# A change to a kernel

A Trainium2 kernel in raw Bass. Each change is traced through the code before it is run; then its result is given, and at the end why.

## The inputs

From the reference program:

~~~python
D_MODEL = 1024
BATCH = 1
SEQ = 256
DEPTH = 2
GRID_W = 64
CTX_LEN = 256
N_MIXERS = 3
MIX_CONV = 0
MIX_ATTN = 1
MIX_MLSTM = 2
NORM_EPS = 1e-6
FFN_HIDDEN = 2816
CONV_WIDTH = 3
ATTN_HEAD_DIM = 128
ATTN_Q_HEADS = D_MODEL // ATTN_HEAD_DIM
ATTN_KV_HEADS = 2
ATTN_GROUP = ATTN_Q_HEADS // ATTN_KV_HEADS
ATTN_Q_DIM = ATTN_Q_HEADS * ATTN_HEAD_DIM
ATTN_KV_DIM = ATTN_KV_HEADS * ATTN_HEAD_DIM
ATTN_QKV_DIM = ATTN_Q_DIM + 2 * ATTN_KV_DIM
Q_BLOCK = 128
ROPE_THETA = 10000.0
MLSTM_HEADS = 4
MLSTM_DV = D_MODEL // MLSTM_HEADS
MLSTM_DK = MLSTM_DV // 2
MLSTM_CHUNK = 64
MLSTM_KD = MLSTM_HEADS * MLSTM_DK
MLSTM_N_GATES = 4 * MLSTM_HEADS
MLSTM_KVG_DIM = MLSTM_KD + D_MODEL + MLSTM_N_GATES
MLSTM_IN_DIM = MLSTM_KVG_DIM + MLSTM_KD + D_MODEL
N_MEM = 256
D_MIX = D_MODEL
SB_HEADS = 8
SB_HEAD_DIM = (D_MIX // 2) // SB_HEADS
SB_WIDTH = SB_HEADS * SB_HEAD_DIM
SB_BLOCK = 128
RET_HEADS = 4
RET_HEAD_DIM = (D_MIX // 2) // RET_HEADS
RET_WIDTH = RET_HEADS * RET_HEAD_DIM
def setup_inputs(seed=0):
    out = dict(first_inputs(seed))
    for name, value in second_inputs(seed + 1).items():
        if name != "x":
            out[name + "_2"] = value
    return out
def setup_inputs(seed=0):
    import zlib
    import numpy as np
    out = dict(_drawn_inputs(seed))
    spreads = {}
    factors = {'attn_q_g': 6.551,
     'attn_k_g': 6.704,
     'mix_norm_2': 3.548,
     'sb_norm_2': 4.801,
     'ret_norm_2': 5.603,
     'xa_norm_2': 8.0,
     'mem_norm_2': 7.642,
     'peer_norm_2': 8.139,
     'final_norm_2': 32.161}
    for name, (base, spread) in spreads.items():
        noise = np.random.default_rng([zlib.crc32(name.encode()), seed]).standard_normal(out[name].shape)
        drawn = base * np.exp(spread * noise) if base else spread * noise
        out[name] = jnp.asarray(drawn.astype(out[name].dtype))
    for name, factor in factors.items():
        out[name] = (out[name] * factor).astype(out[name].dtype)
    return out
~~~

## The kernel

This version passes the check below. Parts that the changes do not touch are left out, as marked.

~~~python
from contextlib import ExitStack, contextmanager
import numpy as np
P = 128
D = 1024
KD = D // P
TOK = 256
F = 2816
KF = F // P
SLOTS = 4
MOD_UNITS = 144
MOD_TILE = [3, 0, 4, 5, 1, 6, 2, 7]
MOD_BY_PE, MOD_BY_DVE = (1, 4, 6), (0, 2, 3, 5, 7)
EARLY = 2 * KD
LATE_PAIRS = (MOD_UNITS - EARLY) // 2
JUNK = 5
# ... lines 16 to 27 left out
PH, PK, NK = 8, 16, 128
SPAN = 384
CTX, LAT = slice(0, TOK), slice(TOK, 2 * TOK)
ROUTING, SPREAD, TRIP = NK // 4, 4, 12
GROUPS = TOK // SPREAD
TRIPS, TRIP_GROUPS = (NK - ROUTING) // TRIP, TRIP * 2 // 3
SPREAD_BEHIND = (1, 2, 3, 4, 6, 7, 8, 9)
# ... lines 35 to 56 left out
class Tally:
    def __init__(self, name):
        self.name, self.n, self.loops = name, 0, []
    def at(self, n):
        value = n
        for reg, per in self.loops:
            value = reg * per + value
        return value
    def next(self, k=1):
        self.n += k
        return self.at(self.n)
    def value(self, ahead=0):
        return self.at(self.n + ahead)
@contextmanager
def repeat(eng, trips, tallies, per):
    start = {t.name: t.n for t in tallies}
    with eng.Fori(0, trips) as i:
        for t in tallies:
            if per.get(t.name):
                t.loops.append((i, per[t.name]))
        yield i
        went = {t.name: t.n - start[t.name] for t in tallies if t.n != start[t.name]}
        wanted = {name: per.get(name) for name in went}
        assert went == wanted, (went, wanted)
    for t in tallies:
        if per.get(t.name):
            t.loops.pop()
            t.n = start[t.name] + trips * per[t.name]
def two_blocks(nc, io):
# ... lines 86 to 90 left out
    with ctx:
# ... lines 92 to 115 left out
        room = (nc.sbuf_usable_end - region) // 4
        class Area:
            def __init__(self, start, cols):
                self.at, self.end = start, start + cols
            def take(self, name, cols, dt=f32, **dims):
                start, self.at = self.at, self.at + cols
                assert self.at <= self.end, (name, self.at - self.end)
                tile = nc.alloc_sbuf_tensor_at(name, [P, cols], dt, offset=region + 4 * start)[:, :]
                if dims:
                    (k, n), = dims.items()
                    tile = tile.rearrange(f"p ({k} t) -> p {k} t", **{k: n})
                return tile
        HOT, H2, ACTS, AHEAD = 7 * SPREAD * P, KD * TOK, 8 * TOK, 8
        hot_area = Area(0, HOT)
        h2_area = Area(HOT + AHEAD, 2 * H2)
# ... lines 131 to 137 stand in the diff
        acts_in = acts_area.take("acts_in", 4 * TOK, b=4)
        late_raw = h2_area.take("late_raw", 4 * UNIT)
        h2_area = Area(HOT + AHEAD, 2 * H2)
        area = arena()
        x1 = area.take("x1", KD * 512, k=KD)
# ... lines 143 to 146 left out
        up_at = area.at - arena_at
# ... lines 148 to 157 left out
        h3_hi = arena(2 * KD * 512 + AHEAD).take("h3_hi", KD * TOK, f32r, k=KD)
        h3_lo = arena(3 * KD * 512 + AHEAD).take("h3_lo", KD * TOK, f32r, k=KD)
        up3_hi = arena(up_at + AHEAD).take("up3_hi", HALF * TOK, f32r, k=HALF)
        up3_lo = arena(up_at + HALF * 512 + AHEAD).take("up3_lo", HALF * TOK, f32r, k=HALF)
# ... lines 162 to 165 left out
        mod_junk = area.take("mod_junk", JUNK * UNIT)
# ... lines 167 to 170 left out
        area.at += AHEAD
# ... lines 172 to 178 left out
        area.at += AHEAD
        mixed_hi = area.take("mixed_hi", KD * TOK, f32r, k=KD)
        mixed_lo = area.take("mixed_lo", KD * TOK, f32r, k=KD)
        area.at += 2 * 512 - AHEAD
        base = area.at - arena_at
# ... lines 184 to 189 left out
        z_at = area.at - arena_at
# ... lines 191 to 199 left out
        mem_hi = Area(acts_at, ACTS).take("mem_hi", KD * TOK, f32r, k=KD)
        mem_lo = Area(0, HOT).take("mem_lo", KD * TOK, f32r, k=KD)
# ... lines 202 to 205 left out
        area.at += AHEAD
# ... lines 207 to 220 left out
        area.at += 2 * TOK
        choice = area.take("choice", 3 * TOK, a=3)
        weight_of = arena().take("weight_of", NK * TOK, j=NK)
        y_rows = arena(4096).take("y_rows", 2 * D, s=2)
        rows_out = arena(2048).take("rows_out", 2 * D, s=2)
        gain_rows = arena(6144).take("gain_rows", D)
        square_rows = arena(7168).take("square_rows", 4 * 512, n=4)
# ... lines 228 to 233 stand in the diff
        hot_gated = hot_area_rows.take("hot_gated", 4 * SPREAD * P, f32r)\
            .rearrange("p (b q a n) -> p b q a n", b=2, a=2, q=SPREAD)
        weighed = hot_area.take("weighed", 2 * TOK, b=2)
        weighed_hi = hot_area.take("weighed_hi", 2 * TOK, f32r, b=2)
        weighed_lo = hot_area.take("weighed_lo", 2 * TOK, f32r, b=2)
        cond_rows = Area(0, HOT).take("cond_rows", 2 * D, s=2)
        cond_row = Area(acts_at, ACTS).take("cond_row", 2 * D)[0:1, :]
# ... lines 241 to 243 left out
        probs = hot[:, 0:1024].rearrange("p (b n) -> p b n", b=2)
        probs_t = hot[:, 1024:2048].rearrange("p (b n) -> p b n", b=2)
        with_sin = hot[:, 2048:3072].rearrange("p (b g t) -> p b g t", b=2, g=2)
        turn_q = hot[:, 3072:3072 + P]
        inverse_tile = hot[:, 3072:3072 + TOK]
        inverse_cos, inverse_sin = hot[:, 2048:2048 + TOK], hot[:, 2048 + TOK:2048 + 2 * TOK]
        swapped = hot[:, 2560:2560 + 2 * TOK].rearrange("p (b t) -> p b t", b=2)
        q_heads = qk[:, 0:4, :].rearrange("p c (g t) -> p (c g) t", g=2)
        q_squares = qk_squares[:, 0:4, :].rearrange("p c (g t) -> p (c g) t", g=2)
        def const(name):
            c = CONSTS.index(name) * P
            return consts[:, c:c + P]
        def mix_const(name):
            c = MIX_CONSTS.index(name) * P
            return tables_m[:, c:c + P]
        after = P * len(MIX_CONSTS)
# ... lines 260 to 264 left out
        ps = [ps_pairs[n // 2][:, n % 2 * 512:(n % 2 + 1) * 512] for n in range(8)]
        sum_row = late_junk[0:1, 0:512]
        def in_pairs(columns):
            return columns.rearrange("p (a t) -> p t a", a=2)
        def pairs_of(bank):
            return bank.rearrange("p (t a) -> p t a", a=2)
        def by_halves(tile):
            return tile.rearrange("p (a t) -> p a t", a=2)
        def unpaired(bank):
            return bank.rearrange("p (t a) -> p a t", a=2)
# ... lines 275 to 295 left out
        unit_used = sem("unit_used")
        for name in [
            "mod_used_pe",
            "mod_used_dve",
            "late_full0", "late_full1",
            "late_used",
# ... lines 302 to 316 left out
            "evacuated",
            "head_summed", "head_rooted", "head_inverted", "head_scaled", "head_normed", "head_turned", "head_ready",
            "score_ready", "max_ready", "exp_ready", "prob_ready", "flipped", "flip_copied", "pv_ready", "o_copied",
            "z_ready", "z_copied", "soft_ready", "stick_in", "stick_summed", "stick_arg", "stick_exp", "broken", "broken_o",
            "ret_scored", "ret_decayed", "ret_o",
            "mixed_ready", "mean_ready", "centred",
# ... lines 323 to 329 stand in the diff
            sem(name)
        S = sems
        def tallies():
            return {n: Tally(n) for n in S}
        block = ctx.enter_context(nc.Block())
        @block.sync
        def _(sp):
            unit = Tally("unit_used")
            def issue(src, cols=UNIT):
                n = unit.n
                if n >= SLOTS:
                    sp.wait_ge(S["low_ready"], unit.value(1 - SLOTS))
                sp.dma_start(raw[:, n % SLOTS * UNIT:n % SLOTS * UNIT + cols], src).then_inc(raw_full[n % SLOTS], 16)
                unit.next()
            def stream(src, count, first=0):
# ... lines 345 to 349 left out
                if trips:
                    with repeat(sp, trips, [unit], {"unit_used": 8}) as i:
# ... lines 352 to 355 left out
            def stream_down(src, half):
                with repeat(sp, KD // 4, [unit], {"unit_used": 8}) as i:
# ... lines 358 to 370 left out
            by_pe, by_dve = Tally("mod_used_pe"), Tally("mod_used_dve")
            by_dve.n = JUNK + len(MOD_BY_DVE)
            for s in range(8):
                if s in MOD_BY_PE:
                    sp.wait_ge(S["mod_used_pe"], by_pe.next())
                else:
                    sp.wait_ge(S["mod_used_dve"], by_dve.next())
# ... lines 378 to 393 left out
            spilled, weighted = [Tally("spilled0"), Tally("spilled1")], Tally("weighted")
            for layer in range(LAYERS):
# ... lines 396 to 405 left out
                def acts_load(pair, slot, stored=1):
                    if stored:
                        sp.wait_ge(S[f"spilled{slot}"], spilled[slot].next(16 * stored))
# ... lines 409 to 413 left out
                sp.wait_ge(S["weighted"], weighted.next(2))
                acts_load(2, 0, 0)
                with repeat(sp, NK // 4 - 2, [unit, *spilled], {"unit_used": 4, "spilled0": 16, "spilled1": 16}) as i:
# ... lines 417 to 420 left out
                sp.wait_ge(S["weighted"], weighted.next(NK - 6))
                weighted.next(4)
                acts_load(PAIRS - 1, 1, 0)
            assert unit.n == UNITS
# ... lines 425 to 433 left out
        def _(pool):
            T = tallies()
            all_t = list(T.values())
# ... lines 437 to 446 left out
            for layer in range(LAYERS):
                pool.wait_ge(S["low_ready"], T["high_ready"].value())
# ... lines 449 to 458 left out
        def _(pe):
            T = tallies()
            all_t = list(T.values())
            unit = T["unit_used"]
            def take():
                slot = unit.n % SLOTS
                pe.wait_ge(S["low_ready"], unit.next())
                return [part[:, slot * UNIT:(slot + 1) * UNIT] for part in (high, low)]
# ... lines 467 to 498 left out
            def wait(name, k=1):
                pe.wait_ge(S[name], T[name].next(k))
# ... lines 501 to 503 left out
            def norm_sums(sq, cols, gathered=True, alone=True):
                def add(k):
# ... lines 506 to 572 left out
            def down_tiles(cols):
                def hidden_tile(k):
                    if k in (0, HALF - 1):
                        pe.wait_ge(S["product_ready"], T["product_ready"].value(2 - (k == 0)))
# ... lines 577 to 599 left out
            def out_tiles(rhs, n, ready=None, gained=False, begun=None):
                for o in range(KD):
# ... lines 602 to 605 left out
                    if gained and o >= 2:
                        pe.wait_ge(S["split"], T["split"].value(o - 1))
# ... lines 608 to 625 left out
            def to_sbuf(n, rhs, t, fresh=False, rows=0, between=None, ready=None, woven=False):
                if T["evacuated"].n:
                    pe.wait_ge(S["evacuated"], T["evacuated"].value(-rows))
# ... lines 629 to 641 left out
            def rows_to_sbuf(lhs, cols, token_tiles, between=None, bank=0):
                if T["evacuated"].n and bank == 0:
                    pe.wait_ge(S["evacuated"], T["evacuated"].value())
# ... lines 645 to 729 left out
            for k in range(KD):
                if k < 2:
                    pe.wait_ge(S["product_ready"], T["product_ready"].value(1 + k))
# ... lines 733 to 806 left out
            def layer_sums():
                wait("gathered")
                pe.wait_ge(S["squared"], T["squared"].value())
# ... lines 810 to 814 left out
            for layer in range(LAYERS):
# ... lines 816 to 831 left out
                pe.wait_ge(S["evacuated"], T["evacuated"].value())
                kept = T["evacuated"].n
# ... lines 834 to 837 left out
                def keys_kept(c):
                    pe.wait_ge(S["evacuated"], T["evacuated"].at(kept + c + 1))
# ... lines 840 to 927 left out
                pe.wait_ge(S["evacuated"], T["evacuated"].value(-2))
# ... lines 929 to 940 left out
                pe.wait_ge(S["evacuated"], T["evacuated"].value())
# ... lines 942 to 947 left out
                pe.wait_ge(S["evacuated"], T["evacuated"].value())
# ... lines 949 to 970 left out
                    mm.then_inc(unit_used, 1)
                    if u == 0:
                        norm_scale(whole, alone=False)
                T["evacuated"].next(24)
                T["split"].next(16)
# ... lines 976 to 981 stand in the diff
                    for q in range(SPREAD):
                        out = pairs_of(ps[2 + g % 2 * 2 + q // 2][:, q % 2 * TOK:(q % 2 + 1) * TOK])
                        mm = pe.matmul(out, hot_rows[:, 1 + g % 2, q, :], hot_gated[:, g % 2, q].rearrange("p a n -> p n a"),
                                       start=True, stop=True)
                    mm.then_inc(S["spread"], 1)
                with repeat(pe, ROUTING // 4, all_t, {"unit_used": 4, "gelu_done": 4}):
                    for e in range(4):
                        hidden(e)
                wait("choice_ready")
                for a in (2, 0, 1):
# ... lines 992 to 1001 stand in the diff
                    wait("weighted")
                    w = take()
                    for s in range(2):
                        for half in range(2):
                            mm = paired3(ps[4 + 2 * s + half][:, :],
                                         [part[:, b, s * P:(s + 1) * P] for part in (weighed_hi, weighed_lo)],
                                         [part[:, half * 512:(half + 1) * 512] for part in w], first, last,
                                         skip_group_check=True)
                            if last and (layer == LAYERS - 1 or (s, half) == (0, 1)):
                                mm.then_inc(S["rows_done"], 1)
# ... lines 1012 to 1015 left out
                with repeat(pe, NK // 4 - 2, all_t, {"unit_used": 4, "weighted": 4}):
# ... lines 1017 to 1019 left out
                if layer == LAYERS - 1:
                    for s in range(2):
                        for k in range(KD):
                            pe.matmul(ps[4 + 2 * s + k // 4][:, k % 4 * P:(k % 4 + 1) * P], x2[:, k, s * P:(s + 1) * P], ident,
                                      start=False, stop=False, skip_group_check=True)
# ... lines 1025 to 1031 left out
                wait("rows_copied", 2)
                for k in range(KD):
                    flip_rows(0, k)
                wait("rows_copied")
                for k in range(KD):
                    if k == KD // 2:
                        wait("row_copied")
                    mm = flip_rows(1, k)
                    if k % 2:
                        mm.then_inc(S["rows_flipped"], 1)
# ... lines 1042 to 1044 left out
        def _(act):
            T = tallies()
            all_t = list(T.values())
            def wait(name, k=1):
                act.wait_ge(S[name], T[name].next(k))
            def refill():
                n = T["unit_used"].n - 1
                slot, value = n % SLOTS, 16 * (n // SLOTS + 2)
                for reg, per in T["unit_used"].loops:
                    assert per % SLOTS == 0
                    value = reg * (per // SLOTS * 16) + value
                act.wait_ge(raw_full[slot], value)
                act.activation(high[:, slot * UNIT:(slot + 1) * UNIT], raw[:, slot * UNIT:(slot + 1) * UNIT], ACT.Copy)\
                    .then_inc(S["high_ready"], 1)
            def used(k=1):
                for n in range(k):
                    wait("unit_used")
# ... lines 1062 to 1067 stand in the diff
            def squares(x, sq, cols, first=None):
                for k in range(KD):
                    square(x, sq, k, cols, first)
            def residual_squares(x, sq, cols, units, table=True, gained=None):
                if table:
                    act.preload_act_table_set("sqrt_and_others")
                for o in range(KD):
# ... lines 1075 to 1077 left out
                    act.wait_ge(S["residual_added"], T["residual_added"].value(2))
                    if gained:
                        hi, gain_at = gained
                        act.activation(hi[:, o, :], x[:, o, :], ACT.Copy, scale=gain_at(o))                            .then_inc(S["normed"], 1)
# ... lines 1082 to 1095 left out
            def high_of(hi, whole, used_behind):
                for k in range(KD):
                    wait("scaled")
                    act.activation(hi[:, k, :], whole(k), ACT.Copy).then_inc(S["normed"], 1)
                    used(used_behind.get(k, 0))
            def down_units(n):
                with repeat(act, n // 8, all_t, {"unit_used": 8}):
                    used(8)
            def late_load(slot, pair):
                act.wait_ge(S["late_used"], T["late_used"].value(1))
                act.dma_start(late_raw[:, slot * 2 * UNIT:(slot + 1) * 2 * UNIT], io["mod_late"][pair])\
                    .then_inc(S[f"late_full{slot}"], 16)
            def activate_tiles(n, func, t, late=None, last=False):
                def tile(f, pair):
                    wait("unit_used")
                    wait("product_ready")
                    act.activation(by_halves(act_out[:, f % 2, 0:t]), unpaired(ps[f % 2][:, 0:t]), func).then_inc(S["activated"], 1)
                    if pair is not None:
                        late_load((late + f + 1) % 2, pair + 1)
                        T["late_used"].next(4)
                    refill()
                    used()
                is_late = late is not None
                with repeat(act, n // 4, all_t, {"unit_used": 8, "product_ready": 4, "late_used": 16 * is_late}) as i:
# ... lines 1120 to 1123 left out
            def to_sbuf(outs, func=ACT.Copy, first=0):
                for u, out in enumerate(outs, first):
                    wait("unit_used")
                    act.activation(by_halves(out), unpaired(ps[u % 4][:, 0:out.shape[-1]]), func).then_inc(S["evacuated"], 1)
                    refill()
            def rows_to_sbuf(outs, units, bank=0):
                used(units)
                for s, out in enumerate(outs):
                    act.activation(out, ps[bank + s][:, 0:out.shape[-1]], ACT.Copy).then_inc(S["evacuated"], 1)
            def softmax_heads(items, scale, keys, out, n_out, ahead=None):
                def flip(n):
                    wait("flipped")
                    act.activation(probs_t[:, n % 2, 0:keys], ps[2 + n % 2][:, 0:keys], ACT.Copy)\
                        .then_inc(S["flip_copied"], 1)
                def result(n):
                    wait("pv_ready")
                    act.activation(out(*items[n]), ps[4 + n % 2][:, 0:n_out * P].rearrange("p (o t) -> p o t", o=n_out),
                                   ACT.Copy).then_inc(S["o_copied"], 1)
# ... lines 1142 to 1163 left out
            both = slice(0, 512)
# ... lines 1165 to 1167 left out
            act.activation(sum_row, ps[7][0:1, :], ACT.Copy).then_inc(S["row_kept"], 1)
            for s in range(SLOTS):
                act.wait_ge(raw_full[s], 16)
                act.activation(high[:, s * UNIT:(s + 1) * UNIT], raw[:, s * UNIT:(s + 1) * UNIT], ACT.Copy)\
# ... lines 1172 to 1198 left out
            def heads_to_sbuf(parts, first):
                for u, (out, squared) in enumerate(parts):
# ... lines 1201 to 1203 left out
                    act.activation(by_halves(squared), bank, ACT.Square).then_inc(S["evacuated"], 1)
# ... lines 1205 to 1216 left out
            def values():
                used(1)
                for s in range(4):
                    act.activation(av[:, s, :], ps[2 + s][:, 0:KVH * HD], ACT.Copy).then_inc(S["evacuated"], 1)
# ... lines 1221 to 1227 left out
            for layer in range(LAYERS):
# ... lines 1229 to 1243 left out
                gates_kept = T["evacuated"].value()
                for hd in range(SBH):
                    wait("z_ready")
                    act.activation(z[:, hd * SPAN:(hd + 1) * SPAN], ps[hd % 4][:, 0:SPAN], ACT.Copy, scale=SBD ** -0.5)\
                        .then_inc(S["z_copied"], 1)
                for half in range(2):
                    wait("z_copied", 4)
                    part = slice(half * 4 * SPAN, (half + 1) * 4 * SPAN)
# ... lines 1252 to 1256 left out
                def memory_keys(c, bank):
                    wait("unit_used")
                    act.activation(by_halves(x_k[:, c, :]), unpaired(ps[bank][:, 0:TOK]), ACT.Copy).then_inc(S["evacuated"], 1)
                    refill()
                def memory_values(half, banks):
                    used(4)
                    for s, n in enumerate(banks):
                        act.activation(x_v[:, s, half * 512:(half + 1) * 512], ps[n][:, :], ACT.Copy)\
# ... lines 1265 to 1281 left out
                for c in range(2):
                    act.activation(heads_o[:, 2 * c:2 * c + 2, :], ps[4 + c][:, :].rearrange("p (c t) -> p c t", c=2),
                                   ACT.Copy)
                wait("ret_o")
                for c in range(2):
                    mm = act.activation(r_qk[:, 2 * c:2 * c + 2, :], ps[6 + c][:, :].rearrange("p (c t) -> p c t", c=2),
                                        ACT.Copy)
# ... lines 1289 to 1307 left out
                residual_squares(x2, squares2, whole, 1, table=False, gained=(h2_hi, layer_gain(16)))
# ... lines 1309 to 1313 left out
                def last_queries():
                    wait("unit_used")
                    act.activation(by_halves(x_q[:, KD - 1, :]), unpaired(ps[(KD - 1) % 4][:, 0:TOK]), ACT.Copy)\
                        .then_inc(S["evacuated"], 1)
                    refill()
# ... lines 1319 to 1322 left out
                def tile_high(k):
                    wait("scaled")
                    act.activation(h2_hi[:, k, :], scaled_tile_of(k), ACT.Copy)\
                        .then_inc(S["tile_high"], 1)
                for u in range(4):
                    for c in query_tiles(u):
                        wait("unit_used")
                        act.activation(by_halves(p_q_hi[:, c, :]), unpaired(ps[c % 4][:, 0:TOK]), ACT.Copy)\
                            .then_inc(S["evacuated"], 1)
                        refill()
# ... lines 1333 to 1339 left out
                    for s in range(2):
                        act.activation(scores[:, s, 4 * u:4 * u + 4, :],
                                       ps[key_bank(u) + s][:, :].rearrange("p (c k) -> p c k", c=4), ACT.Copy,
                                       scale=key_scale[:, s:s + 1])\
                            .then_inc(S["evacuated"], 1)
                    refill()
                T["evacuated"].next(24)
                def held(j, refilled=True):
                    wait("unit_used")
                    if refilled and j % 2 == 0:
                        wait(f"spilled{j // 2 % 2}", 16)
                    act.activation(by_halves(acts_out[:, j % 4, :]), unpaired(ps[j % 2][:, 0:TOK]), ACT.Gelu)\
# ... lines 1352 to 1357 stand in the diff
                wait("x2_stored", 16)
                for j in range(4):
                    held(j, False)
                    if j % 2:
                        spill(j, j // 2)
                with repeat(act, ROUTING // 4 - 3, all_t, {"unit_used": 4, "gelu_done": 4, "spilled0": 16, "spilled1": 16}) as i:
                    for j in range(4):
                        held(j)
                        if j % 2:
                            spill(j, i * 2 + (2 + j // 2))
                wait("best_ready")
                act.activation(ps[7][:, 0:TOK], choice[:, 2, :], ACT.Exp).then_inc(S["gate_exp"], 1)
                for j in range(ROUTING - 8, ROUTING):
                    held(j)
                    if j % 2:
                        spill(j, j // 2)
                for a, out in ((2, gates_of), (0, picked[:, 1, :]), (1, picked[:, 0, :])):
                    wait("choice_flipped")
                    act.activation(out, ps[4 + a][:, 0:TOK], ACT.Copy).then_inc(S["picked_ready"], 1)
                def keep_spread(g, first):
                    wait("spread")
# ... lines 1379 to 1392 stand in the diff
                    used(4)
                act.dma_start(x2, x2_dram).then_inc(S["x2_back"], 16)
                if layer == LAYERS - 1:
                    act.dma_start(gain_rows, io["final_rows"]).then_inc(S["gain_loaded"], 16)
                act.preload_act_table_set("sqrt_and_others")
# ... lines 1398 to 1401 left out
                wait("rows_done")
                for half in range(2):
                    act.activation(y_rows[:, 0, half * 512:(half + 1) * 512], ps[4 + half][:, :], ACT.Copy)\
                        .then_inc(S["rows_copied"], 1)
                wait("unit_used")
                act.activation(y_rows[:, 1, 0:512], ps[6][:, :], ACT.Copy).then_inc(S["rows_copied"], 1)
                refill()
                for b in range(4):
                    T["residual_added"].next()
                    act.wait_ge(S["residual_added"], T["residual_added"].value(2))
                    for k in (2 * b, 2 * b + 1):
                        act.activation(h2_hi[:, k, :], x2[:, k, :], ACT.Copy,
# ... lines 1414 to 1422 left out
            for n in range(4):
                wait("rows_done")
# ... lines 1425 to 1429 left out
            for s in range(2):
                act.wait_ge(S["row_gained"], 2 * s + 1)
                wait("row_inverted")
                act.activation(rows_out[:, s, 0:512], y_rows[:, s, 0:512], ACT.Copy, scale=row_inverse[:, s:s + 1])\
                    .then_inc(S["left_ready"], 1)
        @block.vector
        def _(dve):
            T = tallies()
            all_t = list(T.values())
            def wait(name, k=1):
                dve.wait_ge(S[name], T[name].next(k))
# ... lines 1441 to 1443 left out
            def settle():
                dve.wait_ge(S["dve_step"], T["dve_step"].value())
# ... lines 1446 to 1467 left out
            def gather(sq, k, cols, part=None):
                wait("squared")
                if 1 <= k < KD - 1:
# ... lines 1471 to 1473 left out
                    mark(dve.tensor_tensor(new, old, sq[:, k, cols], ALU.add))
# ... lines 1475 to 1479 left out
            def low_parts(units):
                for _ in range(units):
                    slot = T["high_ready"].n % SLOTS
                    col = slice(slot * UNIT, (slot + 1) * UNIT)
                    wait("high_ready")
                    lower(low[:, col], raw[:, col], high[:, col]).then_inc(S["low_ready"], 1)
            def product_tiles(n, t, split=True, late=None):
# ... lines 1487 to 1491 left out
                def products(f, j):
                    wait("unit_used", 2)
                    wait("activated")
                    a, b = by_halves(act_out[:, f % 2, 0:t]), unpaired(ps[2 + f % 2][:, 0:t])
                    if not split:
                        dve.tensor_tensor(by_halves(conv_in[:, j, :]), a, b, ALU.mult).then_inc(S["product_ready"], 1)
# ... lines 1498 to 1511 left out
            def add_tile(o, j, layer, sub, streams, x=x1, banks=ps[4:6]):
                for n, (c, stream) in enumerate(streams):
                    col = ((layer * 9 + sub * 3 + 2) * KD) * 2 + stream
                    out, old = x1[:, j, c] if x is x1 else x[:, j, :], x1[:, j, c]
                    if len(streams) == 2:
                        bank = unpaired(ps[4 + o][:, :])[:, n, :]
                    else:
                        bank, out, old = unpaired(banks[o][:, 0:TOK]), by_halves(out), by_halves(old)
                    ins = dve.scalar_tensor_tensor(out=out, in0=bank, scalar=mod[:, bass.ds(j * 2 + col, 1)], in1=old,
                                                   op0=ALU.mult, op1=ALU.add)
                ins.then_inc(S["residual_added"], 1)
            def add_down(layer, sub, streams):
                with repeat(dve, KD // 4, all_t, {"unit_used": 8, "high_ready": 8}) as i:
# ... lines 1525 to 1544 left out
            def add_last(layer, sub, cols, streams, units, x=x1, sq=squares1, gained=None, then=None, first=ps[4:6]):
                for o in range(KD):
# ... lines 1547 to 1552 left out
                    if gained:
                        dve.wait_ge(S["residual_added"], T["residual_added"].value(o + 3))
# ... lines 1555 to 1557 left out
                    gather(sq, o, cols if x is x1 else slice(0, TOK))
# ... lines 1559 to 1561 left out
            def late_sum(slot, u, stream):
                dve.wait_ge(S["late_used"], T["late_used"].next())
                dve.tensor_tensor_reduce(out=late_junk,
                                         in0=late_raw[:, (2 * slot + u) * UNIT:(2 * slot + u + 1) * UNIT], in1=cond_rows[:, stream, :],
                                         scale=1.0, scalar=0.0, op0=ALU.mult, op1=ALU.add,
                                         accum_out=mod_sums[:, 0, 2 * u + stream:2 * u + stream + 1])\
                    .then_inc(S["late_used"], 1)
            def late_end(pair):
                dve.wait_ge(S["late_used"], T["late_used"].value(1))
                c = pair * 4 + 2 * EARLY
                mark(dve.tensor_tensor(mod[:, bass.ds(c, 4)], mod_sums[:, 0, 0:4], vecs[:, bass.ds(c + V_MODB, 4)], ALU.add))
# ... lines 1573 to 1579 left out
            def add_gained(parts, first, begun=ps[4:6]):
                for o in range(KD):
                    wait("unit_used")
                    total = unpaired((begun if o < 2 else ps[4:6])[o % 2][:, 0:TOK])
                    mark(dve.tensor_tensor(total, total, by_halves(x2[:, o, :]), ALU.add))
                    settle()
                    dve.tensor_copy(by_halves(x2[:, o, :]), total).then_inc(S["residual_added"], 1)
                    wait("normed")
                    dve.scalar_tensor_tensor(out=by_halves(parts[1][:, o, :]), in0=total,
                                             scalar=layer_vecs[:, first + o:first + o + 1],
                                             in1=by_halves(parts[0][:, o, :].bitcast(f32)), op0=ALU.mult, op1=ALU.subtract)\
# ... lines 1591 to 1595 left out
            def softmax_heads(count, scale, keys, parts, n_out, low_behind=None):
# ... lines 1597 to 1613 left out
                for n in range(count + 3):
                    if n < count:
                        top_of(n)
                    if 1 <= n <= count:
                        normalise(n - 1)
                    if n == low_behind:
                        low_parts(1)
                    if n >= 3:
# ... lines 1622 to 1628 stand in the diff
            wait("cond_ready")
            hold()
            n_dve = 2 * len(MOD_BY_DVE)
            for half in range(2):
                c = 16 * half
                units = list(enumerate(MOD_BY_DVE))
                for turn in ([[(u, s, stream) for u, s in units] for stream in range(2)] if half == 0 else
# ... lines 1636 to 1638 left out
                    for u, s, stream in turn:
                        n = T["mod_used_dve"].n % JUNK
                        dve.wait_ge(mod_full[s], 16 * half + 16)
                        dve.wait_ge(S["mod_used_dve"], T["mod_used_dve"].next())
                        dve.tensor_tensor_reduce(out=mod_junk[:, n * UNIT:(n + 1) * UNIT],
                                                 in0=mod_raw[:, s * UNIT:(s + 1) * UNIT], in1=cond_rows[:, stream, :],
                                                 scale=1.0, scalar=0.0, op0=ALU.mult, op1=ALU.add,
                                                 accum_out=mod_sums[:, half, 2 * u + stream:2 * u + stream + 1])\
                            .then_inc(S["mod_used_dve"], 1)
# ... lines 1648 to 1653 left out
                dve.tensor_tensor(mod[:, c:c + n], ps[half][:, 0:n], vecs[:, c + V_MODB:c + V_MODB + n], ALU.add)\
                    .then_inc(S["mod_added"], 1)
                dve.wait_ge(S["mod_used_dve"], T["mod_used_dve"].value(JUNK))
                mark(dve.tensor_tensor(mod[:, c + n:c + n + n_dve], mod_sums[:, half, :],
                                       vecs[:, c + n + V_MODB:c + n + V_MODB + n_dve], ALU.add))
                settle()
            dve.wait_ge(S["mod_added"], 2 + EARLY // 8)
            def make_gain(layer, sub):
                c = (layer * 3 + sub) * 2 * KD
                mark(dve.scalar_tensor_tensor(out=gain[:, c:c + 2 * KD], in0=mod_col(layer, sub, 1, 0, 0, 2 * KD),
                                              scalar=1.0, in1=vecs[:, V_NORMG + c:V_NORMG + c + 2 * KD],
                                              op0=ALU.add, op1=ALU.mult))
# ... lines 1666 to 1671 left out
            both = slice(0, 512)
            two, one = [(CTX, 1), (LAT, 0)], [(LAT, 0)]
            def modulated(layer, sub, cols, streams, **first):
                def split(k):
                    for c, stream in streams:
                        wait("normed")
                        hi, lo = (h1_hi[:, k, c], h1_lo[:, k, c]) if len(streams) == 2 else (h3_hi[:, k, :], h3_lo[:, k, :])
                        ins = dve.scalar_tensor_tensor(out=lo, in0=h1[:, k, c], scalar=mod_col(layer, sub, 0, k, stream),
                                                       in1=hi.bitcast(f32), op0=ALU.add, op1=ALU.subtract)
# ... lines 1681 to 1685 left out
            def own_residual(k):
                T["residual_added"].next(k)
                dve.wait_ge(S["residual_added"], T["residual_added"].value(2))
# ... lines 1689 to 1709 left out
            def convolve(tiles):
# ... lines 1711 to 1713 left out
                for k in tiles:
                    mark(dve.scalar_tensor_tensor(out=dst(k)[:, :, 1:TOK], in0=src(k)[:, :, 0:TOK - 1], scalar=taps(k, 0),
                                                  in1=dst(k)[:, :, 1:TOK], op0=ALU.mult, op1=ALU.add))
                settle()
                for k in tiles:
                    mark(dve.scalar_tensor_tensor(out=dst(k)[:, :, 0:TOK - 1], in0=src(k)[:, :, 1:TOK], scalar=taps(k, 2),
                                                  in1=dst(k)[:, :, 0:TOK - 1], op0=ALU.mult, op1=ALU.add))
# ... lines 1721 to 1723 left out
            for k in range(KD):
                wait("unit_used")
                for out in (up_hi[:, k, :], conv_in[:, k, :]):
                    mark(dve.tensor_tensor(by_halves(out), by_halves(conv_out[:, k, :]), unpaired(ps[k % 4][:, :]), ALU.mult))
# ... lines 1728 to 1743 left out
            def turn_queries(c, bank):
# ... lines 1745 to 1750 left out
                dve.tensor_tensor(part, part, tmp, ALU.add).then_inc(S["head_ready"], 1)
            def turn_keys(bank):
# ... lines 1753 to 1757 left out
                dve.tensor_tensor(part, part, tmp, ALU.add).then_inc(S["head_ready"], 1)
# ... lines 1759 to 1797 left out
            for layer in range(LAYERS):
# ... lines 1799 to 1865 left out
                def stick_argument(hd):
                    wait("stick_summed")
                    col = slice(hd * SPAN, (hd + 1) * SPAN)
                    dve.tensor_tensor(stick[:, col], ps[hd % 4][:, 0:SPAN], z[:, col], ALU.add).then_inc(S["stick_arg"], 1)
# ... lines 1870 to 1947 left out
                def tile_low(k):
                    wait("tile_high")
                    lower(h2_lo[:, k, :], scaled_tile_of(k), h2_hi[:, k, :]).then_inc(S["tile_low"], 1)
# ... lines 1951 to 2007 left out
                mark(dve.tensor_tensor(cand, halves[:, :, 0, :].rearrange("p g (a o) -> p g a o", o=1).to_broadcast([P, 16, PK, PK]),
                                       halves_p[:, :, 1, :].rearrange("p g (o b) -> p g o b", o=1).to_broadcast([P, 16, PK, PK]),
                                       ALU.add))
# ... lines 2011 to 2026 left out
                for a in range(2):
# ... lines 2028 to 2033 left out
                    if a == 0:
                        mark(dve.tensor_reduce(choice[:, a, :], flat, AX.X, ALU.add))
# ... lines 2036 to 2038 left out
                        mark(dve.tensor_reduce(total, gates_exp, AX.X, ALU.add))
# ... lines 2040 to 2044 left out
                    else:
                        dve.tensor_reduce(choice[:, a, :], flat, AX.X, ALU.add).then_inc(S["choice_ready"], 1)
# ... lines 2047 to 2053 left out
                wide, gated = [P, 2, SPREAD, P], [P, SPREAD, 2, P]
                iota = ps[7][:, 0:P].rearrange("p (a q n) -> p a q n", a=1, q=1).to_broadcast(wide)
                def hot(g, first):
                    def across(tile, shape):
                        return tile[:, :, bass.ds(first, SPREAD)].rearrange("p a (q n) -> p a q n", n=1).to_broadcast(shape)
                    wait("spread")
                    dve.tensor_tensor(hot_rows[:, 0:2 + g % 2:1 + g % 2], iota, across(picked, wide), ALU.is_equal)\
                        .then_inc(S["rows_ready"], 1)
                    wait("rows_ready")
                    each = gates[:, :, bass.ds(first, SPREAD)].rearrange("p a (q n) -> p q a n", n=1)
                    dve.tensor_tensor(hot_gated[:, g % 2],
                                      hot_rows[:, 0].bitcast(f32).rearrange("p q (a n) -> p q a n", a=1).to_broadcast(gated),
                                      each.to_broadcast(gated), ALU.mult).then_inc(S["hot_ready"], 1)
                def collect(g, first):
                    wait("spread_kept")
                    sums = ps_pairs[1 + g % 2][:, :].rearrange("p (q n a) -> p a n q", q=SPREAD, a=2)
# ... lines 2070 to 2086 stand in the diff
                    b = m % 2
                    for out in (weighed_hi[:, b, :], weighed[:, b, :]):
                        mark(dve.tensor_tensor(out, acts_in[:, m % 4, :], weight_of[:, j, :], ALU.mult))
                    settle()
                    lower(weighed_lo[:, b, :], weighed[:, b, :], weighed_hi[:, b, :]).then_inc(S["weighted"], 1)
                dve.wait_ge(S["spread_copied"], T["spread_copied"].value(2))
# ... lines 2093 to 2095 left out
                dve.wait_ge(S["low_ready"], T["high_ready"].value())
# ... lines 2097 to 2102 left out
                with repeat(dve, NK // 4 - 2, all_t, {"unit_used": 4, "dve_step": 8, "high_ready": 4,
# ... lines 2104 to 2118 left out
                dve.tensor_copy(y_rows[:, 1, 512:D], ps[7][:, :]).then_inc(S["row_copied"], 1)
                wait("x2_back", 16)
                def next_tiles(b):
                    for k in (2 * b, 2 * b + 1):
                        lower_gained(k, x2[:, k, :], (h2_hi, h2_lo),
                                     vecs2[:, LAYER_VECS + k:LAYER_VECS + k + 1])
                for b in range(4):
                    wait("rows_flipped")
                    dve.tensor_tensor(x2[:, 2 * b:2 * b + 2, :], ps[b][:, :].rearrange("p (k t) -> p k t", k=2),
                                      x2[:, 2 * b:2 * b + 2, :], ALU.add).then_inc(S["residual_added"], 1)
# ... lines 2129 to 2133 left out
                mark(dve.tensor_tensor(squares0[:, 0:2, :], squares0[:, 0:2, :], squares0[:, 2:4, :], ALU.add))
                settle()
                mark(dve.tensor_tensor(squares0[:, 0:2, :], squares0[:, 0:2, :], squares0[:, 4:6, :], ALU.add))
                settle()
                mark(dve.tensor_tensor(squares0[:, 0, :], squares0[:, 0, :], squares0[:, 1, :], ALU.add))
                wait("squared")
                settle()
                mark(dve.tensor_tensor(squares0[:, 0, :], squares0[:, 0, :], squares0[:, 6, :], ALU.add))
# ... lines 2142 to 2144 left out
            def gained_rows(s, half):
                n, cols = 2 * s + half, slice(half * 512, (half + 1) * 512)
                dve.wait_ge(S["row_squared"], n + 1)
                dve.tensor_tensor(y_rows[:, s, cols], ps[4 + n][:, :], gain_rows[:, cols], ALU.mult).then_inc(S["row_gained"], 1)
            def row_bias_of(s):
                dve.wait_ge(S["row_squared"], 2 * s + 1)
                dve.tensor_scalar(row_bias[:, s:s + 1], row_parts[:, 2 * s:2 * s + 1], 1.0 / D, 1e-6, ALU.mult, ALU.add)\
# ... lines 2152 to 2293 left out
~~~

## The check

Each version is built for the chip and then run in the instruction-level simulator with its race detector on. The run must end, and the outputs must be finite and agree with the reference within bounds. A version can fail by a data race, a semaphore race, a deadlock, NaN or inf, wrong values, a read of memory that it has not written, or a refusal by the build. The simulator fills memory that was never written with NaN and refuses most reads of bytes that still belong to an earlier tile.

## Change 1, to the kernel above

~~~diff
--- before.py
+++ after.py
@@ -131,7 +131,9 @@
         acts_at = HOT + 2 * H2 + 64
         acts_area = Area(acts_at, ACTS)
         arena_at, arena_cols = acts_at + ACTS, NK * TOK
-        assert arena_at + arena_cols <= room, (arena_at + arena_cols - room)
+        kept_at = arena_at + arena_cols
+        assert kept_at + 2 * TOK <= room, (kept_at + 2 * TOK - room)
+        hidden_sum = Area(kept_at, 2 * TOK).take("hidden_sum", 2 * TOK, b=2)
         def arena(first=0):
             return Area(arena_at + first, arena_cols - first)
         acts_out = acts_area.take("acts_out", 4 * TOK, b=4)
@@ -228,6 +230,7 @@
         row_parts, row_bias, row_roots, row_inverse = [stats[:, 52 + c:52 + c + n] for c, n in ((0, 4), (4, 2), (6, 2), (8, 2))]
         h2_hi = h2_area.take("h2_hi", KD * TOK, f32r, k=KD)
         h2_lo = h2_area.take("h2_lo", KD * TOK, f32r, k=KD)
+        h2_both = Area(HOT + AHEAD, 2 * H2).take("h2_both", 2 * KD * TOK, f32r).rearrange("p (b k a t) -> p k b t a", b=2, k=KD, a=2)
         hot = Area(0, HOT).take("hot", HOT)
         hot_area_rows = Area(0, HOT)
         hot_rows = hot_area_rows.take("hot_rows", 3 * SPREAD * P, f32r).rearrange("p (c q n) -> p c q n", c=3, q=SPREAD)
@@ -323,7 +326,7 @@
             "best_ready", "gate_exp", "choice_ready", "choice_flipped", "picked_ready",
             "rows_ready", "hot_ready", "spread", "spread_kept", "spread_copied",
             "spilled0", "spilled1", "acts_back0", "acts_back1",
-            "gelu_done", "weighted", "rows_done", "rows_copied", "row_copied", "rows_flipped",
+            "hidden_kept", "hidden_added", "gelu_done", "weighted", "rows_done", "rows_copied", "row_copied", "rows_flipped",
             "act_step", "dve_step",
             "gain_loaded", "row_squared", "row_biased", "row_rooted", "row_inverted", "row_gained", "left_ready", "right_ready", "out_stored",
         ]:
@@ -976,6 +979,17 @@
                 def hidden(e):
                     wait("gelu_done")
                     project(ps[e % 2][:, 0:TOK], h)
+                def hidden_both(e):
+                    wait("hidden_added")
+                    w = take()
+                    bank = ps[e % 2]
+                    for k in range(KD):
+                        tile = slice(k * P, (k + 1) * P)
+                        pe.matmul(bank.rearrange("p (b t a) -> p b t a", b=2, a=2), w[0][:, tile], h2_both[:, k],
+                                  start=(k == 0), stop=(k == KD - 1), skip_group_check=True)
+                        mm = pe.matmul(pairs_of(bank[:, 0:TOK]), w[1][:, tile], in_pairs(h2_hi[:, k, :]), start=False,
+                                       stop=(k == KD - 1), skip_group_check=True)
+                    mm.then_inc(unit_used, 1)
                 def spread(g):
                     wait("hot_ready")
                     wait("spread_copied")
@@ -992,10 +1006,12 @@
                     for s in range(2):
                         mm = pe.transpose(ps[4 + a][:, s * P:(s + 1) * P], choice[:, a, s * P:(s + 1) * P], ident)
                     mm.then_inc(S["choice_flipped"], 1)
-                with repeat(pe, TRIPS, all_t, {"unit_used": TRIP, "gelu_done": TRIP, "hot_ready": TRIP_GROUPS,
+                pe.wait_ge(S["gelu_done"], T["gelu_done"].value(2))
+                T["gelu_done"].next(TRIP * TRIPS)
+                with repeat(pe, TRIPS, all_t, {"unit_used": TRIP, "hidden_added": TRIP, "hot_ready": TRIP_GROUPS,
                                                "spread_copied": TRIP_GROUPS}):
                     for e in range(TRIP):
-                        hidden(e)
+                        hidden_both(e)
                         if e in SPREAD_BEHIND:
                             spread(SPREAD_BEHIND.index(e))
                 def output(b, first=False, last=False):
@@ -1062,6 +1078,7 @@
                     refill()
             T["gelu_done"].n = 2
             T["spread"].n = 2
+            T["hidden_added"].n = 2
             def square(x, sq, k, cols, first=None):
                 out = first if first is not None and k == 0 else sq[:, k, cols]
                 act.activation(out, x[:, k, cols], ACT.Square).then_inc(S["squared"], 1)
@@ -1352,6 +1369,16 @@
                         .then_inc(S["gelu_done"], 1)
                     T["gelu_done"].next()
                     refill()
+                def keep_hidden(j):
+                    wait("unit_used")
+                    act.activation(hidden_sum[:, j % 2, :], ps[j % 2][:, TOK:2 * TOK], ACT.Copy).then_inc(S["hidden_kept"], 1)
+                    T["hidden_kept"].next()
+                def held_sum(j):
+                    wait("hidden_added")
+                    if j % 2 == 0:
+                        wait(f"spilled{j // 2 % 2}", 16)
+                    act.activation(by_halves(acts_out[:, j % 4, :]), unpaired(hidden_sum[:, j % 2, :]), ACT.Gelu)                        .then_inc(S["gelu_done"], 1)
+                    T["gelu_done"].next()
                 def spill(j, pair):
                     act.wait_ge(S["gelu_done"], T["gelu_done"].value())
                     act.dma_start(acts_dram[pair], acts_out[:, j % 4 - 1:j % 4 + 1, :]).then_inc(S[f"spilled{j // 2 % 2}"], 16)
@@ -1379,14 +1406,17 @@
                     sums = ps_pairs[1 + g % 2][:, :].rearrange("p (q n a) -> p a n q", q=SPREAD, a=2)
                     act.activation(weight_of[:, :, bass.ds(first, SPREAD)], sums[:, 0], ACT.Copy).then_inc(S["spread_kept"], 1)
                 with repeat(act, TRIPS, all_t, {"unit_used": TRIP, "gelu_done": TRIP, "spread": TRIP_GROUPS,
+                                                "hidden_kept": TRIP, "hidden_added": TRIP,
                                                 "spilled0": 4 * TRIP, "spilled1": 4 * TRIP}) as i:
                     for j in range(TRIP):
-                        held(j)
-                        if j % 2:
-                            spill(j, i * (TRIP // 2) + (ROUTING // 2 + j // 2))
+                        keep_hidden(j)
                         if j in SPREAD_BEHIND:
                             g = SPREAD_BEHIND.index(j)
                             keep_spread(g, i * (SPREAD * TRIP_GROUPS) + SPREAD * g)
+                        refill()
+                        held_sum(j)
+                        if j % 2:
+                            spill(j, i * (TRIP // 2) + (ROUTING // 2 + j // 2))
                 for n in range(2):
                     T[f"spilled{n}"].next(16)
                 with repeat(act, NK // 4 - 4, all_t, {"unit_used": 4}):
@@ -1622,7 +1652,7 @@
                         lower_result(n - 3)
             T["gelu_done"].n = 2
             credit = {"mod_added": 2, "product_ready": 2, "residual_added": 2, "gelu_done": 2,
-                      "spread_copied": 2, "spread": 2, "mod_used_dve": JUNK, "late_used": 1}
+                      "spread_copied": 2, "spread": 2, "hidden_added": 2, "mod_used_dve": JUNK, "late_used": 1}
             for c, name in enumerate([name for name, n in credit.items() for _ in range(n)]):
                 dve.memset(stats[:, 32 + c:33 + c], 0.0).then_inc(S[name], 1)
             dve.memset(ones_row, 1.0).then_inc(S["ones_ready"], 1)
@@ -2070,17 +2100,26 @@
                     out = weight_of[:, :, bass.ds(first, SPREAD)]
                     dve.tensor_tensor(out, sums[:, 1], out, ALU.add).then_inc(S["spread_copied"], 1)
                     T["spread_copied"].next()
+                def add_hidden(e):
+                    wait("hidden_kept")
+                    kept = hidden_sum[:, e % 2, :]
+                    dve.tensor_tensor(kept, ps[e % 2][:, 0:TOK], kept, ALU.add).then_inc(S["hidden_added"], 1)
                 hold()
                 with repeat(dve, TRIPS, all_t, {"spread": TRIP_GROUPS, "hot_ready": TRIP_GROUPS, "rows_ready": TRIP_GROUPS,
-                                                "spread_kept": TRIP_GROUPS, "spread_copied": TRIP_GROUPS}) as i:
-                    for g in range(TRIP_GROUPS + 1):
-                        token = i * (SPREAD * TRIP_GROUPS) + SPREAD * g
-                        if g < TRIP_GROUPS:
-                            hot(g, token)
-                        if g:
-                            collect(g - 1, token - SPREAD)
-                        if g < TRIP_GROUPS:
+                                                "spread_kept": TRIP_GROUPS, "spread_copied": TRIP_GROUPS,
+                                                "hidden_kept": TRIP}) as i:
+                    token = lambda g: i * (SPREAD * TRIP_GROUPS) + SPREAD * g
+                    for e in range(TRIP):
+                        if e < 2:
+                            hot(e, token(e))
                             wait("hot_ready")
+                        add_hidden(e)
+                        if e in SPREAD_BEHIND:
+                            g = SPREAD_BEHIND.index(e)
+                            collect(g, token(g))
+                            if g + 2 < TRIP_GROUPS:
+                                hot(g + 2, token(g + 2))
+                                wait("hot_ready")
                 def weigh(m, j):
                     if m % 2 == 0:
                         wait(f"acts_back{m // 2 % 2}", 16)
~~~

### Trace

1. Hunks in order.
- Allocation: `hidden_sum`, 2 x 256 f32 columns, placed at `kept_at` behind the arena.
- `h2_both`: a second f32r name over the bytes of `h2_hi` and `h2_lo`.
- Semaphores `hidden_kept` and `hidden_added` are new.
- PE: `hidden_both(e)` on banks `ps[0]`, `ps[1]`, all 512 columns. One `gelu_done` wait before the loop, and the tally advanced by 96.
- ACT: tally `hidden_added` starts at 2. `keep_hidden`, `held_sum` and a new loop order, with `refill` between them.
- DVE: two more credit memsets in `stats`, and `add_hidden`. The loop is rewritten over `e`, with `hot(g + 2)` after `collect(g)`.

2. Space. HOT = 3584, H2 = 2048, acts_at = 3584+4096+64 = 7744, arena_at = 9792, kept_at = 9792+32768 = 42560, end 43072 columns. Growth is 2048 bytes. `region` depends on lines left out, so the total cannot be formed. The range lies past every arena address, so nothing drawn from `arena()` overlaps it.

3. Does `h2_both` name the right bytes? The second `h2_area` holds exactly 4096 columns, and `h2_hi` plus `h2_lo` take 4096, so nothing can precede them there. Index (b,k,a,t) at 2048b+256k+128a+t is `h2_hi` for b=0 and `h2_lo` for b=1. ACT and DVE write those bytes before routing, which already multiplies them. Both are f32r tiles. Whether a builder check follows names is not shown; by address the bytes are written.

4. Matmul shapes. Output `bank.rearrange(... b=2, a=2)` is [128,2,128,2], and the moving operand `h2_both[:, k]` is [128,2,128,2]. N = 512 and 2 KiB is one bank, the limit the Trainium skill gives in its PSUM page. The stationary operand is 128 columns. The operands have three free dimensions.

5. Accumulation. At k=0 `start=True` clears the bank's bits and writes all 512 columns. The next matmul has `start=False` and adds w_lo*h_hi to columns 0:256, whose bits are now set. After eight k, the left half is hi*hi+lo*hi and the right half is hi*lo. Their sum is the three-product form. Is anything lost by the `stop` on the wide matmul at k=7 before the narrow one? The PSUM page says `last_mm` has no observable effect, and the group check is skipped. The values stand.

6. Element order. Both halves are in (t a) order. ACT copies columns 256:512 flat, DVE adds 0:256 flat, and Gelu reads `unpaired(hidden_sum)` into `by_halves(acts_out)`. This is the old permutation. GpSimd does not touch PSUM here, and the DVE add has one PSUM and one SBUF input, which is legal.

7. Bank reuse on entry. In layer 0 routing PE makes 32 `gelu_done` waits, so n=32. `value(2)` = 34 = two credits plus 32 Gelus, so every old reader of banks 0 and 1 has finished. `next(96)` makes n=128 while ACT reaches 130. Layer 1 first waits for 129, and its second entry wait is 128+32+2 = 162, equal to 130+32. The tallies agree.

8. Bank reuse in the loop. `hidden_added` begins at 2. PE waits: e=0 for 1, e=1 for 2, e=2 for 3, which is `add_hidden(0)`. Trip 4, e=5 is number 53 from 0 and waits for 54, the add of number 51, same parity. The last, number 95, waits for 96, the add of number 93. That add follows `hidden_kept`, so ACT's read of the same bank is also over. ACT and DVE never read one bank together: DVE waits for the ACT copy, and ACT next reads the other bank, or this one after a new PE write. Layer 1 begins at wait 97 with the value 98.

9. ACT tally: `hidden_added` n=2, so `held_sum(0)` waits for 3, the first real add. This matches.

10. Can `keep_hidden(j)` overwrite `hidden_sum[:, j % 2]` before Gelu j-2 has read it? For j=2, `spill(1)` has waited for all Gelus through 1. For j=3 the same wait covers Gelu 1. For j=0 of the next trip `spill(11)` covers 10 and 11. The line `act.wait_ge(S["gelu_done"], T["gelu_done"].value())` closes it. DVE's write of j-2 was waited for in `held_sum(j-2)`.

11. `acts_out` slots: `held_sum` waits for 16 on spilled0 at j=0,4,8 and on spilled1 at j=2,6,10, giving 48 each = 4*TRIP. Pair index i*6+16+j//2 is unchanged, so DRAM order and SP's waits keep.

12. `refill` after `keep_spread` still sees `unit_used.n - 1` = this unit, because nothing between them advances it. The unit was consumed when `keep_hidden` waited, so `high` is free. The raw slot wait is the same expression.

13. DVE loop counts. `hot` runs at e=0,1 and for g=0..5 as g+2: 8 calls, 8 `hot_ready`, 8 `rows_ready`, 8 `spread` waits. `collect` runs 8 times and `add_hidden` 12 times. These match the `per` dictionaries. PE: 12 units, 12 `hidden_added`, 8 spreads. ACT: 12 of each hidden name and 8 spreads.

14. Is a cycle possible? First trip: DVE hot(0), add(0), hot(1), add(1), collect(0), hot(2), add(2), collect(1), hot(3). PE: H0, H1, S0, H2, S1, H3, S2. S0 needs hot(0). H2 needs add(0), which needs ACT's keep(0), which needs H0. collect(0) needs ACT's keep_spread(0), which follows keep(1) and S0. ACT passed held_sum(0) on add(0). hot(2) waits for spread value 3, S0. S2 comes after H3 and needs hot(2), issued at DVE e=1. At e=5 there is no spread, and at e=6 S4 needs hot(4) from e=3. S7 at e=9 needs hot(7), issued at e=7 after collect(5). Next trip, hot(0) waits for S6 and hot(1) for S7, both behind PE e=9. Every need points backwards.

15. `hot_rows[:, 0]` is scratch shared by all calls. Each `hot` is followed by `wait("hot_ready")` before the next, so the second operation's read is finished. Plane 1+g%2 and `hot_gated[:, g % 2]` are guarded by the spread wait, two groups back. Spread banks 2 to 5 keep `spread_copied` with two credits.

16. Credits: formerly 2+2+2+2+2+2+5+1 = 18, columns 32 to 49; now 20, columns 32 to 51. `row_parts` begins at 52. Other users of columns 50 and 51 are not printed.

17. Readers after the loop. `flip_rows` writes banks 0 to 3 after `rows_copied` from ACT, which has passed `held_sum(11)` and therefore the last add. The two new semaphores each have one incrementing engine.

18. The riskiest new access is the ACT rewrite of `hidden_sum`, closed by the `gelu_done` wait in `spill`. What stays open is the unseen room for 2048 bytes, `stats` columns 50 and 51, and any name-based check on `h2_both`. No printed line yields a failure, so the forecast is a pass.

Verdict before the run: it passes the check (chance of passing: 80 in 100).

### Result

The version read memory that it had not written, or went out of bounds.

~~~text
RuntimeError: Attempt to read data for sbuf tensor h2_both_120 (id: 91) accessed memory that's potentially conflicting with
  - h2_hi_118 (line 123, 
~~~

## Trying a fix

The message refuses a read through `h2_both_120`, because the bytes conflict with `h2_hi_118`; the rest of its list is cut. Steps 3 and 18 of the trace left exactly this open. `take` calls `alloc_sbuf_tensor_at` each time, so `h2_hi`, `h2_lo` and `h2_both` are three tensors on columns 3592 to 7688. The normalisation and lowering write through `h2_hi` and `h2_lo`; nothing writes through `h2_both`. At its first wide matmul `hidden_both` reads `h2_both[:, k]`, whose bytes still belong to the other names. The added `h2_both` allocation set this off. The repair must supply one owner for the bytes: allocate 4096 columns once and make all three names views of it. That keeps the one wide moving operand, without a copy. `hidden_sum` and the banks already have one owner each.

~~~diff
--- before.py
+++ after.py
@@ -229,7 +229,8 @@
         square_rows = arena(7168).take("square_rows", 4 * 512, n=4)
         row_parts, row_bias, row_roots, row_inverse = [stats[:, 52 + c:52 + c + n] for c, n in ((0, 4), (4, 2), (6, 2), (8, 2))]
-        h2_hi = h2_area.take("h2_hi", KD * TOK, f32r, k=KD)
-        h2_lo = h2_area.take("h2_lo", KD * TOK, f32r, k=KD)
-        h2_both = Area(HOT + AHEAD, 2 * H2).take("h2_both", 2 * KD * TOK, f32r).rearrange("p (b k a t) -> p k b t a", b=2, k=KD, a=2)
+        h2_parts = h2_area.take("h2_parts", 2 * KD * TOK, f32r)
+        h2_hi = h2_parts[:, 0:KD * TOK].rearrange("p (k t) -> p k t", k=KD)
+        h2_lo = h2_parts[:, KD * TOK:2 * KD * TOK].rearrange("p (k t) -> p k t", k=KD)
+        h2_both = h2_parts.rearrange("p (b k a t) -> p k b t a", b=2, k=KD, a=2)
         hot = Area(0, HOT).take("hot", HOT)
         hot_area_rows = Area(0, HOT)
~~~

Every writer and reader of these bytes now uses one tensor, so the wide matmul reads what the earlier passes wrote under its own name. Addresses, shapes, dtype and the space total stay as they were. The risk is in what the first fault hid: the new loop's semaphores have not yet run to the end, `stats` columns 50 and 51 may have unseen users, and a left-out alias of half the range could react to a larger tensor. The counts in the trace hold on recount, so a pass is likely. Chance of passing: 77 in 100.

The patched version passed the check.

The run confirms that one allocation behind the three `h2` names removes the refusal; it was not on a chip. The patch quiets the ownership check: the same addresses are read in the same order, and it gives up no overlap and no part of the change. "Every writer and reader of these bytes now uses one tensor" is false: `late_raw` is also taken at `HOT + AHEAD`, as its own tensor. The alias risk was a guess at left-out lines.

## Why change 1 failed

The rule comes from the check's text and the message: most reads of bytes that still belong to another tile are refused, this matmul's read among them, and here ownership goes by allocation. Before the change the projections read `h2_hi` and `h2_lo` through the allocations that wrote them.

By the addresses a chip would read the intended bytes, since the instructions carry addresses and not names. Only the checker objects. The failing version was not run on a chip.

The trace in hindsight. Step 3 went wrong. It had the right place, but closed with "by address the bytes are written" and "Whether a builder check follows names is not shown". The check's own text says that the simulator "refuses most reads of bytes that still belong to an earlier tile". Asking who writes those bytes under the name `h2_both` gives no one: the printed writers include `tile_high`, through `h2_hi`, and `tile_low`, through `h2_lo`.

Step 18 listed the name check as open but still ranked the `hidden_sum` rewrite as the riskiest access. Its sentence "No printed line yields a failure" is false: the printed `take("h2_both", ...)` and the matmul that reads it yield this one. The recounted numbers of steps 2, 7 and 8 hold. Step 14 has one slip, which the fix's "The counts in the trace hold on recount" passed over: S6 and S7 are not "both behind PE e=9". In `SPREAD_BEHIND` S6 stands behind e=8 and only S7 behind e=9; the needs still point backwards. The patched version keeps those lines unchanged and passed, so the run shows no second fault there.

To carry over. When a change adds a second allocation over live bytes, check that some instruction writes them through that allocation before the first read. If none does, this simulator refuses most such reads even where every address and value is right, whereas views of one allocation passed.
